# A change to a kernel

A Trainium2 kernel in raw Bass. Each change is traced through the code before it is run; then its result is given, and at the end why.

## The inputs

From the reference program:

~~~python
D_MODEL = 1024
BATCH = 1
SEQ = 512
DEPTH = 1
PLE_DIM = 256
MIX_WIDTH = D_MODEL
ATTN_WIDTH = MIX_WIDTH // 2
CONV_WIDTH = MIX_WIDTH - ATTN_WIDTH
V_DIM = 64
NOPE_DIM = 64
ROPE_DIM = 32
N_ATTN_HEADS = ATTN_WIDTH // V_DIM
Q_RANK = D_MODEL // 4
KV_RANK = D_MODEL // 4
N_CONV_GROUPS = 8
CONV_K = 3
IN_COLS = Q_RANK + KV_RANK + ROPE_DIM + 3 * CONV_WIDTH
D_FF = ((8 * D_MODEL // 3 + 255) // 256) * 256
ROPE_THETA = 10000.0
Q_BLOCK = 128
EPS = 1e-6
DEPTH_2 = 2
CHUNK = 64
N_MIXERS = 2
RET_HEADS = 4
RET_DK = D_MODEL // RET_HEADS
RET_DV = 2 * RET_DK
RET_QK = RET_HEADS * RET_DK
RET_VW = RET_HEADS * RET_DV
ROPE_BASE = 10000.0
ATT_HEADS = 16
ATT_DH = D_MODEL // ATT_HEADS
PAST_CHUNKS = 8
BAND_PAST = PAST_CHUNKS * CHUNK
BAND = (PAST_CHUNKS + 1) * CHUNK
MAX_REL = 256
REL_TABLE = MAX_REL + CHUNK
D_FF_2 = 4 * D_MODEL
_drawn_inputs = setup_inputs
def setup_inputs(seed=0):
    out = dict(first_inputs(seed))
    for name, value in second_inputs(seed + 1).items():
        if name != "x":
            out[name + "_2"] = value
    return out
def setup_inputs(seed=0):
    import zlib
    import numpy as np
    out = dict(_drawn_inputs(seed))
    spreads = {}
    factors = {'ple_norm': 3.065,
     'mix_norm_g_2': 4.024,
     'ret_gn_g_2': 8.0,
     'att_rel_bias_2': 8.0,
     'mlp_norm_g_2': 3.259}
    for name, (base, spread) in spreads.items():
        noise = np.random.default_rng([zlib.crc32(name.encode()), seed]).standard_normal(out[name].shape)
        drawn = base * np.exp(spread * noise) if base else spread * noise
        out[name] = __import__('jax').numpy.asarray(drawn.astype(out[name].dtype))
    for name, factor in factors.items():
        out[name] = (out[name] * factor).astype(out[name].dtype)
    return out
~~~

## The kernel

This version passes the check below. Parts that the changes do not touch are left out, as marked.

~~~python
from contextlib import ExitStack
import concourse.bass as bass
from concourse import mybir
F32 = mybir.dt.float32
F32R = mybir.dt.float32r
I32 = mybir.dt.int32
ALU = mybir.AluOpType
ACT = mybir.ActivationFunctionType
P = 128
S = 512
D = 1024
KD = D // P
CH = 2048
# ... lines 14 to 16 left out
INV_TWO_PI = 0.15915494309189535
ROUND = 12582912.0
TWO_PI = (6.25, 0.03125, 0.00193500518798828125, 3.0199159819e-07)
SIN_MAX = 3.1415925
ANGLE_STEPS = 9
Q_RANK = KV_RANK = 256
ROPE = 32
# ... lines 24 to 26 left out
DQ = NOPE + ROPE
# ... lines 28 to 38 left out
GAIN_ROWS = [("mix_pre_norm", 8), ("q_norm", 2), ("kv_norm", 2), ("conv_w", 12), ("attn_group_norm", 4),
# ... lines 40 to 47 left out
N_GAINS = _row
# ... lines 49 to 61 left out
    def chunk(self, j, i=0):
        return Chunk(self, j, i)
    def group(self, pos, i=0):
        return Group(self, pos, i)
# ... lines 66 to 69 left out
        self.loads = ((ph.chunk0 + j) // 2 + 1) * 16 + i * (ph.chunks // 2 * 16)
# ... lines 71 to 88 left out
MIX = Phase(None, [1] * 3)
UKV = Phase(MIX, [4])
# ... lines 91 to 112 left out
class Norm:
    def __init__(self, prev, n, split):
        self.n, self.split = n, split
# ... lines 116 to 118 left out
        self.out0 = prev.out0 + prev.split if prev else 0
N_MIX = Norm(None, 8, 8)
N_Q = Norm(N_MIX, 2, 2)
N_KV = Norm(N_Q, 2, 2)
N_CONVG = Norm(N_KV, 4, 4)
N_ATTG = Norm(N_CONVG, 4, 4)
N_POST = Norm(N_ATTG, 8, 0)
N_FFN = Norm(N_POST, 8, 8)
N_PLE = Norm(N_FFN, 8, 0)
N_FPOST = Norm(N_PLE, 8, 0)
N_RET = Norm(N_FPOST, 8, 8)
N_MLPA = Norm(N_RET, 8, 8)
# ... lines 131 to 137 stand in the diff
 angle sin_done table kr_hi kr_lo kr_done krope krope_hi krope_lo
 conv_ur conv_tap conv conv_out0 conv_out1 conv_read conv_inv att_weighed w_part kv_hi q_rope qr_hi qr_lo q_nope_hi r_squared ext_built mask_set
 one_s one_mx one_nmx one_exp one_rs one_p one_t one_hi one_lo one_pv one_shift one_o
 post_x o_zero ffn_hi ffn_lo ple_x ple_xhi ple_xlo ple_n ple_e
 ret_part ret_tmp ret_qk_hi ret_qk_lo ret_v ret_v_hi ret_s ret_sd ret_s_hi ret_s_lo ret_pv ret_o ret_sum
 ret_mean ret_d ret_sq ret_acc ret_var ret_ln ret_rstd ret_ys ret_gate ret_y ret_y_hi ret_y_lo
 two_s two_mx two_nmx two_exp two_rs two_p two_t two_hi two_lo two_pv two_shift two_o two_ohi two_olo
 gate_old_hi gate_old_lo gate_old_done gate_e_hi gate_e_lo gate_e_done gate_scaled gate_sum gate_sig
 mlp_sq mlp_hi mlp_lo att_in_hi att_in_lo tab_scaled ffn_silu ffn_part fin_tmp fin_t fin_left fin_right""".split()
def build(nc, T, out):
    ext_rows = nc.dram_tensor("ext_rows", (H2, 64, EXT), F32, kind="Internal").ap()
    with ExitStack() as ctx:
        def sb(name, shape, dt=F32):
            return ctx.enter_context(nc.sbuf_tensor(name, shape, dt))
        s = {name: ctx.enter_context(nc.semaphore(name)) for name in SEMAPHORES}
        raw_ready = [s["raw_ready0"], s["raw_ready1"]]
# ... lines 154 to 158 left out
        hn_hi = sb("hn_hi", [P, KD, S], F32R)
        hn_lo = sb("hn_lo", [P, KD, S], F32R)
# ... lines 161 to 166 left out
        raw = sb("raw", [P, 2, CH])
        w_hi = sb("w_hi", [P, 2, CH], F32R)
        w_lo = sb("w_lo", [P, 2, CH], F32R)
        scr = sb("scr", [P, 6, S])
        tab = sb("tab", [P, 2, S])
        aux = sb("aux", [P, 4, S])
        ident = sb("ident", [P, P])
# ... lines 174 to 178 left out
        freq = sb("freq", [P, 2])
# ... lines 180 to 182 left out
        ps = ctx.enter_context(nc.psum_tensor("ps", [P, 8, S], F32))
# ... lines 184 to 186 left out
        def gain(name, t):
            at = GAIN_AT[name] + t
            return gains[:, at:at + 1]
        block = ctx.enter_context(nc.Block())
        def gain_rows(name):
            lead = " ".join("abc"[:len(T[name].shape) - 1])
            return T[name].rearrange(f"{lead} (t p) -> ({lead} t) p", p=P)
# ... lines 194 to 243 left out
        class Pair:
            name, scale = "", 1.0
# ... lines 246 to 262 left out
        class OnePair(Pair):
            name, scale, negated = "one", DQ ** -0.5, (5, 8)
# ... lines 265 to 326 left out
        def ret_v(ap, j, d):
            return ap[:, 4 + j, d * P:(d + 1) * P]
        @block.sync
        def _(sp):
            def load(c, src, k):
                if not c.early:
                    sp.wait_ge(s["w_lo_ready"], c.number - 1)
                cols = src.shape[-1]
                dst = raw[:, c.slot, 0:k * cols].rearrange("p (k c) -> p k c", k=k)
# ... lines 336 to 349 stand in the diff
                sp.dma_start(aux[at:at + n, 1, 0:P], gain_rows(name)).then_inc(s["rows_in"], 16)
            def conv_weights(half, part):
                at = CONV0 + part * CONV + half * 256
                return w_in[:, :, at:at + 256]
            load(MIX.chunk(2), conv_weights(0, 1), KD)
            load(UKV.chunk(0), T["w_ukv"][0].rearrange("(k p) c -> p k c", p=P), 2)
            sp.wait_ge(s["gains_t"], 2)
            sp.dma_start(aux[:, 1, :], T["c_causal"]).then_inc(s["mask_in"], 16)
            load(UQ.chunk(0), T["w_uq"][0].rearrange("(k p) c -> p k c", p=P), 2)
            for n, (half, part) in enumerate(((0, 2), (1, 1), (1, 2), (0, 0), (1, 0))):
                load(CONVS.chunk(n), conv_weights(half, part), KD)
                if n == 0:
                    sp.wait_ge(s["krope_hi"], 1)
                    sp.wait_ge(s["krope_lo"], 1)
                    for ap in (hid_hi[:, 8, :].bitcast(F32), hid_lo[:, 8, :].bitcast(F32)):
                        for r in range(1, 4):
                            sp.dma_start(ap[32 * r:32 * r + 32, :], ap[0:32, :]).then_inc(s["krep_done"], 16)
# ... lines 367 to 369 left out
            sp.wait_ge(s["conv_out0"], 2)
            sp.wait_ge(s["conv_out1"], 2)
            sp.dma_start(aux[:, 2:4, :].rearrange("p a (b c) -> p (a b) c", b=2),
                         T["p"][0, 0].rearrange("(t p) c -> p t c", p=P)).then_inc(s["p_in"], 16)
# ... lines 374 to 376 left out
            sp.wait_ge(s["norm_stat"], N_ATTG.index + 1)
            sp.wait_ge(s["att_weighed"], 4)
            sp.dma_start(tab[:, :, :], T["c_ret_rope"]).then_inc(s["ret_tab_in"], 16)
# ... lines 380 to 422 left out
            def load_bias(n):
                if n >= 4:
                    sp.wait_ge(s["two_mx"], 8 * ((n - 4) // 2) + 8)
# ... lines 426 to 429 left out
            for j, (kind, g) in enumerate(ATT_ORDER):
                load(ATT.chunk(j), a_out[g] if kind == "o" else a_in["qkv".index(kind), g], 2 if kind == "o" else KD)
                if j == 1:
                    sp.wait_ge(s["ext_out"], H2 * 16)
                    sp.wait_ge(s["mask_set"], 4)
# ... lines 435 to 438 left out
                    load_bias(2 * pair)
                    load_bias(2 * pair + 1)
            load_mlp(MLP_B, 1)
            for t in range(4):
                sp.wait_ge(s["fin_left"], t + 1)
                sp.wait_ge(s["fin_right"], 2 * t + 2)
                sp.dma_start(out[0, t * P:(t + 1) * P, :], final_xt[:, t, :]).then_inc(s["out_done"], 16)
            sp.wait_ge(s["out_done"], 64)
        @block.gpsimd
# ... lines 448 to 459 stand in the diff
            pool.dma_start(ext[:, 255:255 + REL_TABLE], T["att_rel_bias_2"][0]).then_inc(s["ext_in"], 16)
            def lo(number, slot, parts=False):
                pool.wait_ge(s["w_hi_ready"], number + 1)
                for n in range(4):
                    at = slice(n * 512, n * 512 + 512)
                    ins = pool.tensor_tensor(w_lo[:, slot, at], raw[:, slot, at], w_hi[:, slot, at].bitcast(F32),
                                             ALU.subtract)
# ... lines 467 to 473 stand in the diff
                for w_lo_part, w_hi_part, raw_part in parts:
                    ins = pool.tensor_tensor(w_lo_part, raw_part, w_hi_part.bitcast(F32), ALU.subtract)
                ins.then_inc(s["w_lo_ready"], 1)
            def conv_scaled(half):
                xv = CONV_X[half]
                for m in range(2):
                    pool.wait_ge(pair_free[xv.pair], xv.freed(m))
                    if half == 0 and m == 0:
                        pool.wait_ge(s["r_squared"], 1)
                    u = conv_u[2 * half + m]
                    pool.tensor_tensor(u, u, r_squared, ALU.mult).then_inc(s["conv_ur"], 1)
            for n in range(CONVS.chunks):
                if n == 2:
                    conv_scaled(0)
                lo(CONVS.chunk0 + n, (CONVS.chunk0 + n) % 2)
# ... lines 489 to 505 left out
        def _(pe):
            def chunk_ready(c):
                pe.wait_ge(s["w_lo_ready"], c.number + 1)
# ... lines 509 to 515 left out
            def product(c, g, kt, cols, m0, act_hi, act_lo, act_wait=None, ks=None, start=True, stop=True):
                hi = w_hi[:, c.slot, 0:kt * cols].rearrange("p (k c) -> p k c", k=kt)
                lo = w_lo[:, c.slot, 0:kt * cols].rearrange("p (k c) -> p k c", k=kt)
                ks = ks or range(kt)
                if start:
                    group_empty(g)
                for k in ks:
                    if act_wait is not None:
                        act_wait(k)
                    for m in range(2):
                        at = slice((m0 + m) * P, (m0 + m) * P + P)
                        ins = three(ps[:, g.bank(m), :], hi[:, k, at], lo[:, k, at],
                                    act_hi[:, k, :], act_lo[:, k, :], start and k == ks[0], stop and k == ks[-1])
                if stop:
                    ins.then_inc(s["group_done"], 1)
                return ins
            def normed(norm):
                return lambda k: pe.wait_ge(s["norm_lo"], norm.out0 + k + 1)
            def stat(norm, total=ssq):
                pe.wait_ge(s["norm_acc"], norm.acc0 + norm.n - 1)
                if norm.index:
                    pe.wait_ge(s["norm_ln"], norm.index)
                pe.matmul(ps[:, 7, :], ones[:, :], total, start=True, stop=True).then_inc(s["norm_stat"], 1)
            def stat_columns(norm):
                pe.wait_ge(s["norm_acc"], norm.acc0 + norm.n - 1)
                for t in range(4):
                    ins = pe.matmul(ps[:, 6, t:t + 1], ssq[:, t * P:(t + 1) * P], ones[:, 0:1], start=True, stop=True)
# ... lines 543 to 557 stand in the diff
                    ins = pe.transpose(ps[:, 4 + f % 4, t * P:(t + 1) * P], xt[:, t, f * P:(f + 1) * P],
                                       ident[:, :])
                ins.then_inc(s["x_t"], 1)
# ... lines 561 to 588 stand in the diff
            lo = w_lo[:, c.slot, :].rearrange("p (k t c) -> p k t c", k=2, t=2)
            pe.wait_ge(s["norm_lo"], N_KV.out0 + 2)
            for n in range(2):
                g = UKV.group(n)
                group_empty(g)
                for m in range(2):
                    heads = slice((2 * n + m) * P, (2 * n + m) * P + P)
                    for k in range(2):
                        ins = three(ps[:, g.bank(m), :], hi[:, k, 0, heads], lo[:, k, 0, heads],
                                    hid_hi[:, 2 + k, :], hid_lo[:, 2 + k, :], k == 0, k == 1)
                ins.then_inc(s["group_done"], 1)
            for n in range(2):
                g = UKV.group(2 + n)
                group_empty(g)
                for m in range(2):
                    t = slice((2 * n + m) * P, (2 * n + m) * P + P)
# ... lines 605 to 612 left out
            pe.wait_ge(s["norm_lo"], N_Q.out0 + 2)
# ... lines 614 to 657 left out
            def conv_half(m, ks, start=False):
                def wait(k):
                    if m == 0:
                        pe.wait_ge(s["norm_lo"], N_CONVG.out0 + k - 3)
                product(WOUT.chunk(m), WOUT.group(m), KD, 256, 0, hn_hi, hn_lo, wait, ks, start, False)
            def transposes_p():
                pe.wait_ge(s["p_in"], 16)
# ... lines 665 to 670 left out
            for quarter in range(ONE_QUARTERS + 2):
# ... lines 672 to 688 left out
                if phase == 4 and p >= 0:
                    if p == 0:
                        for n in (2, 3):
                            pe.wait_ge(pair_free[n % 2], UKV.group(n).freed(1))
                    pair_values(ONES[p], 0)
                    pair_transposes(ONES[p], 1)
                if quarter < ONE_QUARTERS:
# ... lines 696 to 698 left out
                    ks = range(2 * (quarter % 4), 2 * (quarter % 4) + 2)
# ... lines 700 to 703 left out
                if quarter == ONE_QUARTERS:
                    chunk_ready(WOUT.chunk(0))
                    conv_half(0, range(4, 6), start=True)
            conv_half(0, range(6, 8))
            chunk_ready(WOUT.chunk(1))
            conv_half(1, range(4, 6), start=True)
            stat(N_CONVG)
            conv_half(1, range(6, 7))
            stat(N_ATTG, att_squares[0])
            conv_half(1, range(7, 8))
            transposes_p()
            for m in range(2):
                product(WOUT.chunk(m), WOUT.group(m), KD, 256, 0, hn_hi, hn_lo,
                        (lambda k: pe.wait_ge(s["norm_lo"], N_ATTG.out0 + k + 1)) if m == 0 else None,
                        range(4), start=False)
            def part_ready(k):
# ... lines 720 to 726 stand in the diff
            c = PROJ.chunk(0)
            chunk_ready(c)
            pe.wait_ge(s["p_lo"], 2)
            for n in range(4):
                product(c, PROJ.group(n), 2, 1024, 2 * n, hid_hi[:, 0:2, :], hid_lo[:, 0:2, :])
                if n == 0:
                    stat(N_POST)
            def ffn(ph, i, g_hid, kt, first=False):
                for j in range(kt // 2):
                    for n in range(2):
                        chunk_ready(ph.chunk(2 * j + n, i))
                        product(ph.chunk(2 * j + n, i), ph.group(2 * j + n, i), KD, 256, 0, hn_hi, hn_lo,
                                (normed(N_FFN), stat_at(N_FFN, 3))[n] if first and j == 0 else None)
                        if ph is FFN and not first and j == 0 and n == 0:
                            stat(N_PLE)
# ... lines 742 to 749 left out
            def gate_product(m, ks, wait, start=True, stop=True):
                return product(GATE.chunk(m), GATE.group(m), KD, 256, 0, hn_hi, hn_lo, wait, ks, start, stop)
# ... lines 752 to 839 left out
            def mlp(ph, norm, base):
                def body(i, first=False):
                    for m in range(4):
                        chunk_ready(ph.chunk(m, i))
                        waits = {0: normed(norm), 1: stat_at(norm, 3)}
# ... lines 845 to 939 left out
        def _(act):
            def split(c):
                act.wait_ge(raw_ready[c.slot], c.loads)
                if not c.early:
                    act.wait_ge(s["group_done"], c.two_before)
                act.activation(w_hi[:, c.slot, :], raw[:, c.slot, :], ACT.Copy).then_inc(s["w_hi_ready"], 1)
# ... lines 946 to 949 left out
            def square(norm, t, src, into=sq):
                if t == 0:
                    if norm.index:
                        act.wait_ge(s["norm_stat"], norm.index)
                    act.activation(ssq, src, ACT.Square).then_inc(s["norm_sq"], 1)
                else:
                    used = norm.acc0 + max(0, t - 2)
                    if used:
                        act.wait_ge(s["norm_acc"], used)
                    act.activation(into[:, t % 2, :], src, ACT.Square).then_inc(s["norm_sq"], 1)
            def rsqrt_columns(nth, dim, columns=ps[:, 6, 0:4]):
# ... lines 961 to 964 left out
                act.activation(r_col[:, 0:4], r_col[:, 0:4], ACT.Exp, scale=-0.5).then_inc(s["col_r"], 1)
            def rsqrt(norm, dim, r=r_bc):
# ... lines 967 to 970 left out
                act.activation(r, r, ACT.Exp, scale=-0.5).then_inc(s["norm_r"], 1)
            def hi_tile(norm, t, dst):
                before = N_MIX.split + (N_CONVG.split if norm is N_ATTG else 0)
                act.wait_ge(s["norm_tmp"], norm.out0 - before + t + 1)
                act.activation(dst, tmp[:, t % 2, :], ACT.Copy).then_inc(s["norm_hi"], 1)
            def gained_hi(norm, t, at):
                act.activation(hn_hi[:, t, :], x[:, t, :], ACT.Copy, scale=gain(*at)).then_inc(s["norm_hi"], 1)
            def gained_x(norm, adding, name, row, following):
                for t in range(KD):
                    g = adding[t // 2]
                    act.wait_ge(pair_free[g.pair], g.freed(t % 2))
                    gained_hi(norm, t, (name, row + t))
                    if t < 2:
                        square(norm, t, x[:, t, :])
                split(following)
# ... lines 986 to 1004 stand in the diff
            act.activation(kr_dst[:, :, 0:64], kr_raw, ACT.Copy)
            act.activation(kr_dst[:, :, 64:128], kr_raw, ACT.Copy).then_inc(s["kr_hi"], 1)
            act.wait_ge(s["memset_done"], 2)
            rsqrt(N_MIX, D, rstd[:, :])
            act.wait_ge(s["gains_t"], 2)
            act.activation(gains[:, n0:], ps[:, 6, n0:N_GAINS], ACT.Copy).then_inc(s["gains_ready"], 1)
            g = MIX.group(0)
            for m in range(2):
                act.wait_ge(pair_free[g.pair], g.freed(m))
                square(N_Q, m, o_buf[:, m, :])
            split(MIX.chunk(2))
            act.wait_ge(s["angle"], ANGLE_STEPS)
            act.activation(tab[:, 1, :], aux[:, 2, :], ACT.Sin).then_inc(s["sin_done"], 1)
            act.activation(tab[:, 0, :], aux[:, 2, :], ACT.Sin, scale=0.5).then_inc(s["sin_done"], 1)
            act.preload_act_table_set("natural_log_exp_and_others")
            rsqrt(N_Q, Q_RANK)
            for t in range(2):
                act.wait_ge(pair_free[MIX.group(1).pair], MIX.group(1).freed(t))
                square(N_KV, t, o_buf[:, 2 + t, :])
            def split_parts(c, parts):
                act.wait_ge(raw_ready[c.slot], c.loads)
# ... lines 1026 to 1028 left out
                ins.then_inc(s["w_hi_ready"], 1)
# ... lines 1030 to 1036 left out
            act.activation(hid_hi[0:32, 8, :], aux[0:32, 0, :], ACT.Copy).then_inc(s["krope_hi"], 1)
            def conv_gate(half):
                g = CONV_C[half]
                group_ready(g)
                for m in range(2):
                    act.activation(conv_u[2 * half + m], ps[:, g.bank(m), :], ACT.Copy).then_inc(pair_free[g.pair], 1)
            conv_gate(0)
            split_parts(UQ.chunk(0), uq_parts())
            for n in range(2):
                g = UKV.group(n)
                group_ready(g)
                for m in range(2):
                    act.activation(hid_hi[:, 4 + 2 * n + m, :], ps[:, g.bank(m), :], ACT.Copy).then_inc(s["kv_hi"], 1)
            for n in range(2):
                g = UKV.group(2 + n)
                group_ready(g)
                for m in range(2):
                    act.activation(head_parts(2 * n + m)[0], ps[:, g.bank(m), :].rearrange("p (h c) -> p h c", h=H1),
                                   ACT.Copy).then_inc(s["kv_hi"], 1)
            split(CONVS.chunk(0))
            for r in range(2):
                act.wait_ge(s["q_rope"], r + 1)
                act.activation(hid_hi[:, 9 + r, :], tmp[:, r, :], ACT.Copy).then_inc(s["qr_hi"], 1)
# ... lines 1060 to 1072 left out
            def pair_prob_hi(a, b):
                if a.p or b:
                    act.wait_ge(a.sem("pv"), 2 * a.p + b)
                for j, done in T_ORDER[b]:
                    act.wait_ge(a.sem("t"), 8 * a.p + 4 * b + done)
                    act.activation(a.pt(0, j), a.trans_ps(b, j), ACT.Copy).then_inc(a.sem("hi"), 1)
            def pair_shift(a, b):
# ... lines 1080 to 1083 left out
                act.activation(o_shift[here, :], a.out_ps(b)[there, :], ACT.Copy).then_inc(a.sem("shift"), 1)
            def conv_first_tap(half):
                for m in range(2):
                    act.wait_ge(s["conv_ur"], 2 * half + m + 1)
                    act.activation(conv_y[2 * half + m], conv_u[2 * half + m], ACT.Copy,
                                   scale=gain("conv_w", 2 * half + m)).then_inc(s["conv_tap"], 1)
            def conv_hi(half):
                for t in (2 * half, 2 * half + 1):
                    act.wait_ge(s[f"conv_out{half}"], t % 2 + 1)
                    act.activation(hn_hi[:, 4 + t, :], conv_u[t], ACT.Copy, scale=gain("conv_group_norm", t))\
                        .then_inc(s["norm_hi"], 1)
# ... lines 1095 to 1129 left out
            act.activation(rstd[:, :], ps[:, 7, :], ACT.Ln, scale=1.0 / CONV, bias=eps[:, 0:1]).then_inc(s["norm_ln"], 1)
            act.wait_ge(s["norm_ln"], N_CONVG.index + 1)
            act.activation(inverse, rstd[:, :], ACT.Exp, scale=0.5).then_inc(s["conv_inv"], 1)
            act.wait_ge(s["conv_inv"], 1)
            act.activation(rstd[:, :], rstd[:, :], ACT.Exp, scale=-0.5).then_inc(s["norm_r"], 1)
# ... lines 1135 to 1142 left out
            for m, following in enumerate((WOUT.chunk(2), WOUT.chunk(3), PROJ.chunk(0), None)):
# ... lines 1144 to 1150 left out
                if m == 0:
                    for f in range(2):
                        act.wait_ge(s["p_t"], f + 1)
                        act.activation(hid_hi[:, f, :], ps[:, 4 + f, :], ACT.Copy).then_inc(s["p_hi"], 1)
# ... lines 1155 to 1169 left out
            def spread_ext(n):
                act.dma_start(ext_rows[n], ext[n:n + 1, :].unsqueeze(1).to_broadcast([1, 64, EXT]))\
                    .then_inc(s["ext_out"], 16)
            def gate_up(ph, i, g_hid, pairs, first=False):
                for j in range(pairs):
# ... lines 1175 to 1192 left out
                    for m in range(2):
                        act.wait_ge(s["ffn_part"], g_hid + 2 * j + m + 1)
                        act.activation(hid_hi[:, 2 * j + m, :], tmp[:, m, :], ACT.Copy).then_inc(s["ffn_hi"], 1)
# ... lines 1196 to 1207 left out
            for m in range(4):
# ... lines 1209 to 1215 left out
                for t in range(GATE_SPLIT):
                    if m == 0:
                        act.activation(hn_hi[:, t, :], x[:, t, :], ACT.Copy).then_inc(s["gate_old_hi"], 1)
                    if m == 1:
                        act.activation(gate_e_hi[:, t, :], o_buf[:, t, :], ACT.Copy,
                                       scale=gain("ffn_post_norm", t)).then_inc(s["gate_e_hi"], 1)
            split(FFN_LAST.chunk(11))
            rsqrt(N_FPOST, D)
            for n, t in enumerate(GATE_ORDER):
# ... lines 1225 to 1227 left out
                act.activation(hn_hi[:, t, :], x[:, t, :], ACT.Copy).then_inc(s["ple_xhi"], 1)
# ... lines 1229 to 1235 left out
            for t in range(2):
                act.wait_ge(s["gate_sum"], t + 1)
                act.activation(aux[:, 2 + t, :], aux[:, 2 + t, :], ACT.Sigmoid).then_inc(s["gate_sig"], 1)
# ... lines 1239 to 1262 left out
            act.dma_start(aux[:, :, :], T["c_decay"]).then_inc(s["decay_in"], 16)
# ... lines 1264 to 1273 left out
            def head(h, first=False):
# ... lines 1275 to 1295 left out
                for d in range(4):
                    act.wait_ge(s["ret_pv"], h * 4 + d + 1)
                    act.activation(o_buf[:, d, :], ps[:, 4 + d, :], ACT.Copy).then_inc(s["ret_o"], 1)
# ... lines 1299 to 1309 left out
                act.activation(rstd[:, :], rstd[:, :], ACT.Exp, scale=-0.5).then_inc(s["ret_rstd"], 1)
                act.preload_act_table_set("silu_and_others")
                for n in range(2):
# ... lines 1313 to 1320 left out
                    for t in (2 * n, 2 * n + 1):
                        act.wait_ge(s["ret_y"], h * 4 + t + 1)
                        act.activation(hid_hi[:, 12 + t, :], o_buf[:, t, :], ACT.Copy).then_inc(s["ret_y_hi"], 1)
# ... lines 1324 to 1371 left out
            def take(j):
                kind, four = ATT_ORDER[j]
                g, slot = ATT.group(ATT.upto[j]), 8 * (four % 2)
                if kind == "v":
                    group_ready(g)
                    for t in range(4):
                        at = slice((t % 2) * 256, (t % 2) * 256 + 256)
                        act.activation(token_parts(four, t)[0], ps[:, g.bank(t // 2), at].rearrange("p (h c) -> p h c", h=4),
                                       ACT.Copy, scale=r_col[:, t:t + 1]).then_inc(s["att_in_hi"], 1)
# ... lines 1381 to 1393 left out
            def pair_out_hi(p):
# ... lines 1395 to 1397 left out
                act.activation(PAIRS[p].out(0), o_sum, ACT.Copy).then_inc(s["two_ohi"], 1)
# ... lines 1399 to 1440 left out
        def _(dve):
            def sums(norm, t, squares=sq):
                dve.wait_ge(s["norm_sq"], norm.sq0 + t + 1)
                if t >= 2:
                    dve.wait_ge(s["norm_acc"], norm.acc0 + t - 1)
                dve.tensor_tensor(ssq, ssq, squares[:, t % 2, :], ALU.add).then_inc(s["norm_acc"], 1)
# ... lines 1447 to 1449 left out
            def low(norm, name, src, base, slot):
                hi_ap, lo_ap = base
                dve.wait_ge(s["norm_r"], norm.index + 1)
                for t in range(norm.n + 1):
                    if t < norm.n:
                        if norm.out0 + t >= 2:
                            dve.wait_ge(s["norm_lo"], norm.out0 + t - 1)
                        dve.scalar_tensor_tensor(tmp[:, t % 2, :], src(t), gain(*name(t)), r_bc, ALU.mult,
                                                 ALU.mult).then_inc(s["norm_tmp"], 1)
                    if t:
                        dve.wait_ge(s["norm_hi"], norm.out0 + t)
                        dve.tensor_tensor(lo_ap[:, slot + t - 1, :], tmp[:, (t - 1) % 2, :],
                                          hi_ap[:, slot + t - 1, :].bitcast(F32), ALU.subtract)\
                            .then_inc(s["norm_lo"], 1)
            def gained_lo(norm, t, at):
                dve.wait_ge(s["norm_hi"], norm.out0 + t + 1)
                dve.scalar_tensor_tensor(hn_lo[:, t, :], x[:, t, :], gain(*at), hn_hi[:, t, :].bitcast(F32),
                                         ALU.mult, ALU.subtract).then_inc(s["norm_lo"], 1)
            def values_lo(h):
                for t in range(4):
                    g = RET.group(2 + t // 2, h)
                    dve.wait_ge(s["ret_v_hi"], h * 4 + t + 1)
                    dve.scalar_tensor_tensor(hid_lo[:, 4 + t, :], ps[:, g.bank(t % 2), :], r_col[:, t:t + 1],
                                             hid_hi[:, 4 + t, :].bitcast(F32), ALU.mult, ALU.subtract)\
                        .then_inc(pair_free[g.pair], 1)
            def scaled(g, m, dst, r=r_bc):
                dve.tensor_tensor(dst, ps[:, g.bank(m), :], r, ALU.mult).then_inc(pair_free[g.pair], 1)
            def group_ready(g):
                dve.wait_ge(s["group_done"], g.done)
# ... lines 1479 to 1509 stand in the diff
            for at in (0, 64):
                ins = dve.tensor_tensor(kr[1][:, :, at:at + 64], kr_raw, kr[0][:, :, at:at + 64].bitcast(F32),
                                        ALU.subtract)
            ins.then_inc(s["kr_lo"], 1)
            r = rstd[:, :]
            dve.wait_ge(s["norm_r"], N_MIX.index + 1)
            group_ready(MIX.group(0))
            for m in range(2):
                scaled(MIX.group(0), m, o_buf[:, m, :], r)
            all_sums(N_Q)
            dve.tensor_tensor(r_squared, r, r, ALU.mult).then_inc(s["r_squared"], 1)
            dve.wait_ge(s["ext_in"], 16)
# ... lines 1522 to 1524 left out
            dve.tensor_scalar(ext[:, 0:255], ext[:, 0:255], ext[:, 255:256], None, ALU.add)\
                .then_inc(s["ext_built"], 1)
            dve.wait_ge(s["sin_done"], 2)
            dve.tensor_scalar(tab[:, 1, :], tab[:, 1, :], freq[:, 1:2], None, ALU.mult).then_inc(s["table"], 1)
            dve.tensor_tensor(tab[:, 0, :], tab[:, 0, :], tab[:, 0, :], ALU.mult).then_inc(s["table"], 1)
            dve.wait_ge(s["table"], 2)
            dve.tensor_scalar(tab[:, 0, :], tab[:, 0, :], -2.0, 1.0, ALU.mult, ALU.add).then_inc(s["table"], 1)
# ... lines 1532 to 1535 left out
            dve.wait_ge(s["gains_ready"], 2)
# ... lines 1537 to 1540 left out
            dve.tensor_tensor(aux[0:32, 0, :], ps[0:32, 4, :], tab[0:32, 0, :], ALU.mult).then_inc(s["krope"], 1)
# ... lines 1542 to 1550 left out
            dve.tensor_tensor(hid_lo[0:32, 8, :], aux[0:32, 0, :], hid_hi[0:32, 8, :].bitcast(F32),
                              ALU.subtract).then_inc(s["krope_lo"], 1)
# ... lines 1553 to 1559 left out
            for n in range(2):
                g = UKV.group(2 + n)
                for m in range(2):
                    hi_part, lo_part = head_parts(2 * n + m)
                    dve.wait_ge(s["kv_hi"], 4 + 2 * n + m + 1)
                    dve.tensor_tensor(lo_part, ps[:, g.bank(m), :].rearrange("p (h c) -> p h c", h=H1),
                                      hi_part.bitcast(F32), ALU.subtract).then_inc(pair_free[g.pair], 1)
            for r in range(2):
# ... lines 1568 to 1574 left out
                dve.tensor_tensor(tmp[:, r, :], tmp[:, r, :], sq[:, r, :], ALU.add).then_inc(s["q_rope"], 1)
            for r in range(2):
                dve.wait_ge(s["q_rope"], r + 1)
                dve.wait_ge(s["qr_hi"], r + 1)
                dve.tensor_tensor(hid_lo[:, 9 + r, :], tmp[:, r, :], hid_hi[:, 9 + r, :].bitcast(F32),
                                  ALU.subtract).then_inc(s["qr_lo"], 1)
            for n in range(2):
                g = UQ.group(2 + n)
                for m in range(2):
                    tile = 2 * n + m
                    dve.wait_ge(s["q_nope_hi"], tile + 1)
                    dve.tensor_tensor(Q_NOPE_LO[tile], ps[:, g.bank(m), :], probs_t[:, tile, :].bitcast(F32),
                                      ALU.subtract).then_inc(pair_free[g.pair], 1)
# ... lines 1588 to 1611 left out
            def pair_sum(a, b):
                here = a.rows(b)
                dve.wait_ge(a.sem("shift"), 2 * a.p + b + 1)
                dve.tensor_tensor(a.summed(b), a.out_ps(b)[here, :], o_shift[here, :], ALU.add).then_inc(a.sem("o"), 1)
# ... lines 1616 to 1639 left out
            def conv_lo(half):
                for t in (2 * half, 2 * half + 1):
                    dve.wait_ge(s["norm_hi"], N_CONVG.out0 + t + 1)
                    dve.scalar_tensor_tensor(hn_lo[:, 4 + t, :], conv_u[t], gain("conv_group_norm", t),
                                             hn_hi[:, 4 + t, :].bitcast(F32), ALU.mult, ALU.subtract)\
                        .then_inc(s["norm_lo"], 1)
            dve.wait_ge(s["mask_in"], 16)
# ... lines 1647 to 1680 left out
            for norm, squares in ((N_CONVG, conv_squares), (N_ATTG, att_squares)):
                for t in range(1, 4):
# ... lines 1683 to 1685 left out
                    dve.tensor_tensor(squares[0], squares[0], squares[t], ALU.add).then_inc(s["norm_acc"], 1)
# ... lines 1687 to 1691 left out
            for t in range(5):
                if t < 4:
                    dve.wait_ge(s["att_weighed"], t + 1)
                    if t > 1:
                        dve.wait_ge(s["norm_lo"], N_ATTG.out0 + t - 1)
                    dve.tensor_tensor(tmp[:, t % 2, :], o_buf[:, t, :], r_bc, ALU.mult).then_inc(s["norm_tmp"], 1)
                if t:
                    dve.wait_ge(s["norm_hi"], N_ATTG.out0 + t)
                    dve.tensor_tensor(hn_lo[:, t - 1, :], tmp[:, (t - 1) % 2, :], hn_hi[:, t - 1, :].bitcast(F32),
                                      ALU.subtract).then_inc(s["norm_lo"], 1)
# ... lines 1702 to 1709 left out
            for f in range(2):
                dve.wait_ge(s["p_hi"], f + 1)
                dve.tensor_tensor(hid_lo[:, f, :], ps[:, 4 + f, :], hid_hi[:, f, :].bitcast(F32),
                                  ALU.subtract).then_inc(s["p_lo"], 1)
# ... lines 1714 to 1725 left out
            for t in range(KD):
# ... lines 1727 to 1729 left out
                dve.tensor_tensor(x[:, t, :], x[:, t, :], tmp[:, t % 2, :], ALU.add).then_inc(s["post_x"], 1)
# ... lines 1731 to 1795 left out
            for n, t in enumerate(GATE_ORDER):
# ... lines 1797 to 1799 left out
                dve.tensor_tensor(x[:, t, :], x[:, t, :], tmp[:, n % 2, :], ALU.add).then_inc(s["ple_x"], 1)
# ... lines 1801 to 1808 left out
            for m in range(2):
                dve.tensor_tensor(aux[:, 2 + m, :], ps[:, 4 + m, :], r_bc, ALU.mult).then_inc(s["gate_scaled"], 1)
            for m in range(2):
                dve.wait_ge(s["gate_scaled"], m + 1)
                dve.wait_ge(pair_free[first.pair], first.freed(m))
                dve.tensor_tensor(aux[:, 2 + m, :], aux[:, m, :], aux[:, 2 + m, :], ALU.add).then_inc(s["gate_sum"], 1)
            dve.wait_ge(s["ple_n"], KD)
            def gated(m, t):
# ... lines 1817 to 1826 left out
                dve.tensor_tensor(x[:, k, :], x[:, k, :], tmp[:, t, :], ALU.add).then_inc(s["ple_e"], 1)
# ... lines 1828 to 1850 left out
            def head(h, last_head=False):
                last = RET.group(1, h)
                dve.wait_ge(pair_free[last.pair], last.empty)
                for n in range(2):
# ... lines 1855 to 1867 left out
                    dve.tensor_tensor(tmp[:, 1, :], tmp[:, 1, :], sq[:, 1, :], ALU.add).then_inc(s["ret_tmp"], 1)
# ... lines 1869 to 1890 left out
                for t in range(4):
                    dve.scalar_tensor_tensor(o_buf[:, t, :], ps[:, 4, :], -1.0 / RDV, o_buf[:, t, :], ALU.mult,
                                             ALU.add).then_inc(s["ret_d"], 1)
                for t in range(1, 4):
# ... lines 1895 to 1897 left out
                    dve.tensor_tensor(ssq, ssq, sq[:, t % 2, :], ALU.add).then_inc(s["ret_acc"], 1)
# ... lines 1899 to 1972 left out
            for h in range(4):
                dve.memset(aux[0:64, h, 448:512], MASKED).then_inc(s["mask_set"], 1)
            mlp(MLP_A, N_MLPA, 0, N_ATT, ("mix_norm_g_2", 8))
            dve.wait_ge(s["norm_r"], N_ATT.index + 1)
            def scale(j):
# ... lines 1978 to 2089 left out
def constants():
    import numpy as np
    f = np.float32
    half = ROPE // 2
    inv_freq = f(1) / (f(10000) ** (np.arange(half, dtype=f) / f(half)))
    part = np.arange(P)
    freq = np.stack([inv_freq[part % half], np.where(part % ROPE < half, -1, 1)], 1).astype(f)
# ... lines 2097 to 2125 left out
~~~

## The check

Each version is built for the chip and then run in the instruction-level simulator with its race detector on. The run must end, and the outputs must be finite and agree with the reference within bounds. A version can fail by a data race, a semaphore race, a deadlock, NaN or inf, wrong values, a read of memory that it has not written, or a refusal by the build. The simulator fills memory that was never written with NaN and refuses most reads of bytes that still belong to an earlier tile.

## Change 1, to the kernel above

~~~diff
--- before.py
+++ after.py
@@ -131,7 +131,7 @@
 N_ATT = Norm(N_MLPA, 8, 8)
 N_MLPB = Norm(N_ATT, 8, 8)
 N_FINAL = Norm(N_MLPB, 8, 0)
-SEMAPHORES = """x_in0 x_in1 p_in rows0_in rows_in pos_in ident_in freq_in kr_in mask_in ext_in ext_out bias_in0
+SEMAPHORES = """first_in0 first_in1 first_in2 first_in3 first_hi p_in rows_in pos_in ident_in kr_in mask_in ext_in ext_out bias_in0
  bias_in1 bias_in2 bias_in3 decay_in ret_tab_in krep_done out_done raw_ready0 raw_ready1 w_hi_ready w_lo_ready group_done
  pair_free0 pair_free1 memset_done gains_t gains_ready x_t x_copied p_t p_hi p_lo
  norm_sq norm_acc norm_stat norm_ln norm_r col_stat col_ln col_r norm_tmp norm_hi norm_lo
@@ -336,14 +336,13 @@
                 sp.dma_start(dst, src).then_inc(raw_ready[c.slot], 16)
             w_in = T["w_in"][0].rearrange("(k p) c -> p k c", p=P)
             xt = o_buf[:, :, :].rearrange("p (t h) s -> p t (h s)", t=4)
-            sp.dma_start(ident[:, :], T["c_ident"]).then_inc(s["ident_in"], 16)
-            name, n = GAIN_ROWS[0]
-            sp.dma_start(aux[0:n, 1, 0:P], gain_rows(name)).then_inc(s["rows0_in"], 16)
-            load(MIX.chunk(0), w_in[:, :, 0:256], KD)
-            for half in range(2):
-                at = slice(half * 512, half * 512 + 512)
-                for t in range(4):
-                    sp.dma_start(xt[:, t, at], T["x"][0, t * P:(t + 1) * P, at]).then_inc(s[f"x_in{half}"], 16)
+            x_rows = T["x"][0].rearrange("(t p) c -> p t c", p=P)
+            first_w = raw[:, 0, :].rearrange("p (k c) -> p k c", k=KD)
+            for n in range(4):
+                ks, at = slice(2 * n, 2 * n + 2), slice(256 * n, 256 * n + 256)
+                sp.dma_start(xt[:, :, at], x_rows[:, :, at]).then_inc(s[f"first_in{n}"], 16)
+                sp.dma_start(first_w[:, ks, :], w_in[:, ks, 0:256])\
+                    .then_inc(raw_ready[0] if n == 3 else s[f"first_in{n}"], 16)
             load(MIX.chunk(1), w_in[:, :, 256:512], KD)
             for name, n in GAIN_ROWS[1:]:
                 at = GAIN_AT[name]
@@ -448,12 +447,10 @@
         def _(pool):
             pool.memset(ones[:, :], 1.0).then_inc(s["memset_done"], 1)
             pool.memset(eps[:, :], EPS).then_inc(s["memset_done"], 1)
-            pool.dma_start(tab[:, 0, :].bitcast(I32), bass.AP(T["positions"].tensor, 0, [[0, P], [1, S]]))\
-                .then_inc(s["pos_in"], 16)
-            pool.dma_start(freq[:, :], T["c_freq"]).then_inc(s["freq_in"], 16)
             kr_raw = aux[:, 0, :].rearrange("p (k c) -> p k c", k=KD)
             w_in = T["w_in"][0].rearrange("(k p) c -> p k c", p=P)
             at = Q_RANK + KV_RANK
+            pool.wait_ge(s["first_in2"], 32)
             for dst, src, n in ((0, 0, 32), (32, 16, 16), (48, 0, 16)):
                 pool.dma_start(kr_raw[:, :, dst:dst + n], w_in[:, :, at + src:at + src + n])\
                     .then_inc(s["kr_in"], 16)
@@ -467,7 +464,8 @@
                     if parts and n < 3:
                         ins.then_inc(s["w_part"], 1)
                 ins.then_inc(s["w_lo_ready"], 1)
-            for c in range(UKV.chunk0):
+            pool.wait_ge(s["w_lo_ready"], 1)
+            for c in range(1, UKV.chunk0):
                 lo(c, c % 2)
             for ph, parts in ((UKV, ukv_parts()), (UQ, uq_parts())):
                 pool.wait_ge(s["w_hi_ready"], ph.chunk0 + 1)
@@ -543,15 +541,14 @@
                 ins.then_inc(s["col_stat"], 1)
             def stat_at(norm, at):
                 return lambda k: stat(norm) if k == at else None
-            pe.wait_ge(s["ident_in"], 16)
-            pe.wait_ge(s["rows0_in"], 16)
+            pe.wait_ge(s["ident_in"], 32)
             n0 = GAIN_ROWS[0][1]
             pe.transpose(ps[:, 6, 0:n0], aux[0:n0, 1, 0:P], ident[0:n0, 0:n0]).then_inc(s["gains_t"], 1)
             xt = o_buf[:, :, :].rearrange("p (t h) s -> p t (h s)", t=4)
             pe.wait_ge(s["gains_ready"], 1)
             def transpose_x(f):
-                if f % 4 == 0:
-                    pe.wait_ge(s[f"x_in{f // 4}"], 64)
+                if f % 2 == 0:
+                    pe.wait_ge(s[f"first_in{f // 2}"], 16 if f == 6 else 32)
                 if f >= 4:
                     pe.wait_ge(s["x_copied"], f - 3)
                 for t in range(4):
@@ -561,28 +558,34 @@
             def next_x(k):
                 if k + 3 < KD:
                     transpose_x(k + 3)
+                if k == 6:
+                    chunk_ready(MIX.chunk(0))
+                elif k % 2 == 0:
+                    pe.wait_ge(s["w_part"], k // 2 + 1)
                 pe.wait_ge(s["norm_lo"], N_MIX.out0 + k + 1)
+            def stat_and_gains(k):
+                if k == 4:
+                    pe.wait_ge(s["memset_done"], 2)
+                    stat(N_MIX)
+                if k == 6:
+                    pe.wait_ge(s["x_copied"], KD)
+                    pe.wait_ge(s["rows_in"], 16 * (len(GAIN_ROWS) - 1))
+                    pe.transpose(ps[:, 6, 0:N_GAINS], aux[0:N_GAINS, 1, 0:P], ident[0:N_GAINS, 0:N_GAINS])\
+                        .then_inc(s["gains_t"], 1)
             for f in range(3):
                 transpose_x(f)
-            chunk_ready(MIX.chunk(0))
             product(MIX.chunk(0), MIX.group(0), KD, 256, 0, hn_hi, hn_lo, next_x)
-            pe.wait_ge(s["memset_done"], 2)
-            stat(N_MIX)
-            pe.wait_ge(s["rows_in"], 16 * (len(GAIN_ROWS) - 1))
-            pe.transpose(ps[:, 6, 0:N_GAINS], aux[0:N_GAINS, 1, 0:P], ident[0:N_GAINS, 0:N_GAINS])\
-                .then_inc(s["gains_t"], 1)
             chunk_ready(MIX.chunk(1))
-            product(MIX.chunk(1), MIX.group(1), KD, 256, 0, hn_hi, hn_lo)
-            stat(N_Q)
+            product(MIX.chunk(1), MIX.group(1), KD, 256, 0, hn_hi, hn_lo, stat_and_gains)
             pe.wait_ge(s["kr_lo"], 1)
             for k in range(KD):
                 ins = three(ps[:, 4, :], hid_hi[:, 4 + k // 4, (k % 4) * P:(k % 4) * P + P],
                             hid_lo[:, 4 + k // 4, (k % 4) * P:(k % 4) * P + P],
                             hn_hi[:, k, :], hn_lo[:, k, :], k == 0, k == KD - 1)
             ins.then_inc(s["kr_done"], 1)
+            stat(N_Q)
             chunk_ready(MIX.chunk(2))
-            stat(N_KV)
-            product(MIX.chunk(2), MIX.group(2), KD, 256, 0, hn_hi, hn_lo)
+            product(MIX.chunk(2), MIX.group(2), KD, 256, 0, hn_hi, hn_lo, stat_at(N_KV, 3))
             c = UKV.chunk(0)
             chunk_ready(c)
             hi = w_hi[:, c.slot, :].rearrange("p (k t c) -> p k t c", k=2, t=2)
@@ -720,7 +723,7 @@
                 if k == 6:
                     chunk_ready(WOUT.chunk(2))
                 elif k % 2 == 0:
-                    pe.wait_ge(s["w_part"], k // 2 + 1)
+                    pe.wait_ge(s["w_part"], 3 + k // 2 + 1)
             product(WOUT.chunk(2), WOUT.group(2), KD, 256, 0, hn_hi, hn_lo, part_ready)
             chunk_ready(WOUT.chunk(3))
             product(WOUT.chunk(3), WOUT.group(3), KD, 256, 0, hn_hi, hn_lo)
@@ -986,19 +989,42 @@
                 for t in range(2, KD):
                     square(norm, t, x[:, t, :])
             n0 = GAIN_ROWS[0][1]
+            act.dma_start(ident[:, :], T["c_ident"]).then_inc(s["ident_in"], 16)
+            act.dma_start(aux[0:n0, 1, 0:P], gain_rows(GAIN_ROWS[0][0])).then_inc(s["ident_in"], 16)
+            act.preload_act_table_set("natural_log_exp_and_others")
             act.wait_ge(s["gains_t"], 1)
             act.activation(gains[:, 0:n0], ps[:, 6, 0:n0], ACT.Copy).then_inc(s["gains_ready"], 1)
-            split(MIX.chunk(0))
-            act.preload_act_table_set("natural_log_exp_and_others")
+            act.dma_start(tab[:, 0, :].bitcast(I32), bass.AP(T["positions"].tensor, 0, [[0, P], [1, S]]))\
+                .then_inc(s["pos_in"], 16)
+            act.dma_start(freq[:, :], T["c_freq"]).then_inc(s["pos_in"], 16)
             act.wait_ge(s["gains_ready"], 1)
+            def x_kept(f):
+                act.wait_ge(s["norm_lo"], N_MIX.out0 + f + 1)
+                act.activation(x[:, f, :], ps[:, 4 + f % 4, :], ACT.Copy).then_inc(s["x_copied"], 1)
+            def x_square(f):
+                act.wait_ge(s["x_copied"], f + 1)
+                square(N_MIX, f, x[:, f, :])
             for f in range(KD):
+                if f % 2 == 0:
+                    if f == 6:
+                        act.wait_ge(raw_ready[0], MIX.chunk(0).loads)
+                    else:
+                        act.wait_ge(s[f"first_in{f // 2}"], 32)
+                    at = slice(f * 256, f * 256 + 512)
+                    act.activation(w_hi[:, 0, at], raw[:, 0, at], ACT.Copy)\
+                        .then_inc(s["w_hi_ready" if f == 6 else "first_hi"], 1)
                 act.wait_ge(s["x_t"], f + 1)
-                act.activation(x[:, f, :], ps[:, 4 + f % 4, :], ACT.Copy).then_inc(s["x_copied"], 1)
-                act.wait_ge(s["x_copied"], f + 1)
-                gained_hi(N_MIX, f, ("mix_pre_norm", f))
-                square(N_MIX, f, x[:, f, :])
-                if f == 2:
+                act.activation(hn_hi[:, f, :], ps[:, 4 + f % 4, :], ACT.Copy, scale=gain("mix_pre_norm", f))\
+                    .then_inc(s["norm_hi"], 1)
+                if f:
+                    x_kept(f - 1)
+                if f == 4:
                     split(MIX.chunk(1))
+                if f > 4:
+                    x_square(f - 5)
+            x_kept(KD - 1)
+            for f in range(3, KD):
+                x_square(f)
             kr_dst = hid_hi[:, 4:6, :].rearrange("p a (k c) -> p (a k) c", c=P)
             kr_raw = aux[:, 0, :].rearrange("p (k c) -> p k c", k=KD)
             act.wait_ge(s["kr_in"], 48)
@@ -1479,31 +1505,51 @@
             def add_to(g, m, dst):
                 dve.tensor_tensor(dst, ps[:, g.bank(m), :], dst, ALU.add).then_inc(pair_free[g.pair], 1)
             hn, hid = (hn_hi, hn_lo), (hid_hi, hid_lo)
-            dve.wait_ge(s["freq_in"], 16)
-            dve.wait_ge(s["pos_in"], 16)
-            a, n = aux[:, 2, :], aux[:, 3, :]
-            steps = [
-                lambda: dve.tensor_copy(a, tab[:, 0, :].bitcast(I32)),
-                lambda: dve.tensor_scalar(a, a, freq[:, 0:1], None, ALU.mult),
-                lambda: dve.tensor_scalar(n, a, INV_TWO_PI, ROUND, ALU.mult, ALU.add),
-                lambda: dve.tensor_scalar(n, n, ROUND, None, ALU.subtract),
-                lambda: dve.scalar_tensor_tensor(a, n, -TWO_PI[0], a, ALU.mult, ALU.add),
-                lambda: dve.scalar_tensor_tensor(a, n, -TWO_PI[1], a, ALU.mult, ALU.add),
-                lambda: dve.scalar_tensor_tensor(a, n, -TWO_PI[2], a, ALU.mult, ALU.add),
-                lambda: dve.scalar_tensor_tensor(a, n, -TWO_PI[3], a, ALU.mult, ALU.add),
-                lambda: dve.tensor_scalar(a, a, SIN_MAX, -SIN_MAX, ALU.min, ALU.max),
-            ]
-            assert len(steps) == ANGLE_STEPS
-            for k, step in enumerate(steps):
-                if k:
-                    dve.wait_ge(s["angle"], k)
-                step().then_inc(s["angle"], 1)
-            dve.wait_ge(s["gains_ready"], 1)
-            for f in range(KD):
-                dve.wait_ge(s["x_copied"], f + 1)
-                gained_lo(N_MIX, f, ("mix_pre_norm", f))
-                if f:
-                    sums(N_MIX, f)
+            def first_low(n):
+                at = slice(n * 512, n * 512 + 512)
+                if n == 3:
+                    dve.wait_ge(s["w_hi_ready"], 1)
+                else:
+                    dve.wait_ge(s["first_hi"], n + 1)
+                dve.tensor_tensor(w_lo[:, 0, at], raw[:, 0, at], w_hi[:, 0, at].bitcast(F32), ALU.subtract)\
+                    .then_inc(s["w_lo_ready" if n == 3 else "w_part"], 1)
+            def x_low(f):
+                dve.wait_ge(s["norm_hi"], N_MIX.out0 + f + 1)
+                dve.scalar_tensor_tensor(hn_lo[:, f, :], ps[:, 4 + f % 4, :], gain("mix_pre_norm", f),
+                                         hn_hi[:, f, :].bitcast(F32), ALU.mult, ALU.subtract).then_inc(s["norm_lo"], 1)
+            def angle_less(n, period):
+                dve.wait_ge(s["angle"], n)
+                dve.scalar_tensor_tensor(angle, turns, -period, angle, ALU.mult, ALU.add).then_inc(s["angle"], 1)
+            angle, turns = aux[:, 2, :], aux[:, 3, :]
+            first_low(0)
+            x_low(0)
+            x_low(1)
+            first_low(1)
+            x_low(2)
+            dve.wait_ge(s["pos_in"], 32)
+            dve.tensor_copy(angle, tab[:, 0, :].bitcast(I32)).then_inc(s["angle"], 1)
+            dve.wait_ge(s["angle"], 1)
+            dve.tensor_scalar(angle, angle, freq[:, 0:1], None, ALU.mult).then_inc(s["angle"], 1)
+            x_low(3)
+            first_low(2)
+            dve.wait_ge(s["angle"], 2)
+            dve.tensor_scalar(turns, angle, INV_TWO_PI, ROUND, ALU.mult, ALU.add).then_inc(s["angle"], 1)
+            x_low(4)
+            dve.wait_ge(s["angle"], 3)
+            dve.tensor_scalar(turns, turns, ROUND, None, ALU.subtract).then_inc(s["angle"], 1)
+            angle_less(4, TWO_PI[0])
+            x_low(5)
+            first_low(3)
+            sums(N_MIX, 1)
+            x_low(6)
+            sums(N_MIX, 2)
+            x_low(7)
+            for f in range(3, KD):
+                sums(N_MIX, f)
+                if f in (4, 5, 6):
+                    angle_less(f + 1, TWO_PI[f - 3])
+            dve.wait_ge(s["angle"], 8)
+            dve.tensor_scalar(angle, angle, SIN_MAX, -SIN_MAX, ALU.min, ALU.max).then_inc(s["angle"], 1)
             kr = [ap[:, 4:6, :].rearrange("p a (k c) -> p (a k) c", c=P) for ap in hid]
             kr_raw = aux[:, 0, :].rearrange("p (k c) -> p k c", k=KD)
             dve.wait_ge(s["kr_hi"], 1)
~~~

### Trace

1. Hunks in order.
 - SEMAPHORES: drops `x_in0/1`, `rows0_in`, `freq_in`; adds `first_in0..3`, `first_hi`.
 - Sync queue: x and the chunk 0 weights arrive in four interleaved pieces, on `first_in{n}`, the last weight piece on `raw_ready[0]`.
 - Pool: position and frequency DMAs go; the `kr_in` DMAs wait for `first_in2`; `lo` starts at chunk 1.
 - PE: `ident_in` 32, per-piece waits in `transpose_x` and `next_x`, stat and gain transpose moved into chunk 1's product, `stat(N_Q)` and `stat(N_KV)` moved.
 - PE later: `w_part` threshold plus 3.
 - ACT: issues four small DMAs, splits chunk 0 by quarter, reads banks 4 to 7 straight into `hn_hi`, keeps and squares x later.
 - DVE: makes chunk 0's `w_lo`, `x_low` from PSUM, angle steps interleaved with them.

2. Sync pieces. For n = 0, 1, 2 both DMAs add 16 to `first_in{n}`, so only 32 means both landed; `first_in3` gets 16 from x alone. PE waits `16 if f == 6 else 32`, and ACT waits 32 for pieces 0 to 2, `raw_ready[0]` at `MIX.chunk(0).loads` for piece 3. That value is (0 // 2 + 1) * 16 = 16, and one DMA supplies it. Columns: ks = 2n, 2n+1 at 256 each give raw columns 512n to 512n+511, the slice `f * 256` to `f * 256 + 512` at f = 2n. The counts agree.

3. `ident_in` and `pos_in`. Each takes two DMAs of 16 and each reader waits 32. The Trainium skill's DMA page states that data has landed only at the full count; 32 over two DMAs is the full count of both. ACT reads `gains_t` 1 only after PE's transpose, so no cycle: the `ident_in` DMAs, which that transpose needs, are issued ahead of that wait.

4. PSUM banks 4 to 7. Is one bank read by ACT and DVE together, which the Trainium skill's PSUM page calls a collision? For f = 0: PE transposes to bank 4, `x_t` 1; ACT writes `hn_hi`, `norm_hi` 1; DVE `x_low(0)` waits `norm_hi` 1, then `norm_lo` 1; ACT's `x_kept(0)` waits `norm_lo` 1, then `x_copied` 1; PE's transpose 4 waits `x_copied` 1. For f = 7, bank 7, the same chain holds, with no later transpose. `stat(N_MIX)` writes bank 7 after `norm_acc` 7, which follows the square of tile 7 and so `x_copied` 8. The gain transpose into bank 6 waits `x_copied` KD. Every pair is serial.

5. Does the interleaving deadlock? DVE `sums(N_MIX, 1)` needs `norm_sq` 2, from `x_square(1)` at ACT f = 6, which comes after `x_kept(5)`, needing `norm_lo` 6; `x_low(5)` is ahead of that sum on DVE. `sums(N_MIX, 2)` needs `x_square(2)` at f = 7, after `x_kept(6)`; `x_low(6)` is ahead too. Square 3 uses `norm_acc` 1, given by `sums(1)`. PE's transpose 7 is issued in `next_x(4)` before its `w_part` 3 wait and needs `x_copied` 4, from ACT f = 4. All of these move forward.

6. `w_part`. DVE gives 1, 2, 3 in `first_low(0..2)`; PE waits k // 2 + 1 at k = 0, 2, 4, so 1, 2, 3. Later the pool gives three more and PE waits 4, 5, 6. Pool is held behind `w_lo_ready` 1, which DVE raises in `first_low(3)`, after those three on a FIFO queue. Closed.

7. `w_hi_ready`. Chunk 0's last quarter should raise it to 1, and DVE tests `dve.wait_ge(s["w_hi_ready"], 1)` in `first_low(3)`. Which increment arrives first on ACT? The loop by hand:
 - f = 0: quarter 0, `first_hi` 1. f = 2: quarter 1, `first_hi` 2.
 - f = 4: quarter 2, `first_hi` 3; then `hn_hi` tile 4, `x_kept(3)`, and `if f == 4: split(MIX.chunk(1))`. That split ends with `.then_inc(s["w_hi_ready"], 1)`, so the count becomes 1 here.
 - f = 5: `hn_hi` tile 5, `x_kept(4)`, `x_square(0)`.
 - f = 6: wait `raw_ready[0]`, then `w_hi[:, 0, 1536:2048]`, and `w_hi_ready` becomes 2.
 So the value 1 stands for chunk 1's split in slot 1, not for quarter 3 of chunk 0.

8. Could chunk 1's split be held until quarter 3 for another reason? It waits `raw_ready[1]`, and under `if not c.early` for `group_done`. Neither involves an ACT instruction that is later on the same in-order queue, so the split's increment always precedes quarter 3's.

9. Does another wait on DVE cover quarter 3? Before `first_low(3)` DVE has `x_low(5)`, which waits `norm_hi` 6. ACT raises that at f = 5, before the quarter 3 activation. `angle_less(4, ...)` waits on DVE's own `angle`. `first_low(3)` then reads `raw[:, 0, 1536:2048]` and `w_hi[:, 0, 1536:2048]`. Nothing after `norm_hi` 6 orders ACT's f = 6 write. Indeed ACT must still run `x_kept(4)`, `x_square(0)` and the raw wait after `norm_hi` 6, while DVE needs only `x_low(5)`. The read and the write of `w_hi` slot 0 are unordered, and the read may well come first and pick up bytes never written.

10. Consequences. `w_lo_ready` 1 is raised on that read, so `chunk_ready(MIX.chunk(0))` on PE at k = 6 passes without quarter 3's `w_hi` being ordered either. Pool's `lo(1, 1)` waits `w_hi_ready` 2, which comes after both activations and is sound.

11. Remaining places. `angle` counts 1 to 9 in order: copy, multiply, round, subtract, `angle_less(4..7)`, clamp after 8; `turns` and `angle` each follow a wait on the previous step. `stat(N_Q)` waits `norm_ln` for its index before rewriting bank 7, and `stat(N_KV)` likewise. The pool's kr DMAs write aux row 0, apart from rows 1 to 3 used by gains and angles.

12. Weighing: the one fault is the `w_hi_ready` 1 wait met by chunk 1's split. It holds on every schedule, because ACT's order is fixed. Its form is an unordered DVE read against an ACT write of `w_hi[:, 0, 1536:2048]`. Both increments come from one in-order queue, so the wait itself is not ambiguous. The forecast is a data race report, with an unwritten or NaN read as the nearest alternative.

Verdict before the run: it fails with a data race (chance of passing: 4 in 100).

### Result

The version read memory that it had not written, or went out of bounds.

~~~text
RuntimeError: Attempt to read data for sbuf tensor w_hi (id: 17) accessed memory that's uninitialized
~~~

## Trying a fix

Steps 7 and 9 found it: the uninitialized `w_hi` (id: 17) is quarter 3, `w_hi[:, 0, 1536:2048]`, read by `first_low(3)`. Count 1 must mean that quarter, so chunk 1's split belongs after it; this also preserves chunk numbering for every reader of `w_hi_ready`.

~~~diff
--- before.py
+++ after.py
@@ -1019,5 +1019,5 @@
                 if f:
                     x_kept(f - 1)
-                if f == 4:
+                if f == 6:
                     split(MIX.chunk(1))
                 if f > 4:
~~~

At f = 6 quarter 3 now raises `w_hi_ready` to 1 before `split(MIX.chunk(1))` makes it 2, so DVE and pool each wait for their own chunk. The risk to check is a cycle: `sums(N_MIX, 1)` needs `x_square(1)`, as before behind the split, but the split likely waits only for `raw_ready[1]`, chunk 1 being early. A second fault hidden by the early stop is the larger doubt. Chance of passing: 88 in 100.

The patched version passed the check.

The run confirms the reordering and shows no cycle (simulator only, not run on a chip). The patch cures the fault; it gives up the split at f = 4, which now follows quarter 3, `x_t` 7 and `norm_lo` 6. "Count 1 must mean that quarter" is too strong: DVE waiting for 2 would order the read too. That chunk 1 is early and the split waits only for `raw_ready[1]` was guessed from left-out lines.

## Why change 1 failed

A count says how many increments have come, not whose: a threshold stands for one producer's write only if the count cannot reach it without that producer's increment or one ordered after the write. This rule comes from the code. Before the change `split(MIX.chunk(0))` stood ahead of `split(MIX.chunk(1))` on ACT, and the pool's `lo` asked for `number + 1`, so count and chunk agreed.

A chip could be harmed too: where DVE reads first, it would subtract stale bytes and give a wrong `w_lo` quarter (not run).

The trace in hindsight. Step 12 chose the wrong symptom: "The forecast is a data race report, with an unwritten or NaN read as the nearest alternative." Step 9 had already set out that, after `norm_hi` 6, ACT runs `x_kept(4)`, `x_square(0)` and a raw wait while DVE runs `x_low(5)` and then reads. No earlier printed line writes slot 0's quarter 3, so a read that comes before ACT's write finds unwritten bytes; the run likely stopped at that read, before the conflicting write was made.

Step 10 also misleads about PE: `chunk_ready` does pass early, but PE's read of `w_hi` is not left unordered. At k = 6 `next_x` next waits `norm_lo` 7; `x_low(6)` waits `norm_hi` 7, which ACT raises after the quarter 3 activation. PE's read of `w_hi` is therefore ordered; its `w_lo` operand is what is bad. The patched version leaves these waits as they were.

To carry over. When a split into parts shares a counter with the next chunk's split, list the increments in queue order and check which one meets each threshold. If the reader then precedes the buffer's first write, forecast an uninitialized read ahead of a race.
